# A change to a kernel

A Trainium2 kernel in raw Bass. Each change is traced through the code before it is run; then its result is given, and at the end why.

## The inputs

From the reference program:

~~~python
D_MODEL = 2048
BATCH = 1
SEQ = 256
DEPTH = 2
DEC_BATCH = 8
DEC_SEQ = 1
PAST_LEN = 2048
PAGE_SIZE = 128
N_EVEN = (DEPTH + 1) // 2
N_ODD = DEPTH // 2
N_HEADS = 16
HEAD_DIM = 96
KV_HEADS = 4
HPG = N_HEADS // KV_HEADS
ATT_W = N_HEADS * HEAD_DIM
KVW = 2 * KV_HEADS * HEAD_DIM
CMP_BLOCK = 32
SEL_BLOCK = 64
SEL_RATIO = SEL_BLOCK // CMP_BLOCK
TOP_K = 16
WINDOW = 512
SEL_QBLK = 32
WIN_QBLK = 128
ROPE_THETA = 10000.0
SCALE = HEAD_DIM ** -0.5
FORCE = 1e9
NEG = -1e30
CONV_CH = D_MODEL // 4
CONV_W = 31
POOL_CH = D_MODEL // 4
POOL_WINDOWS = (2, 4, 8, 16)
POOL_GROUPS = len(POOL_WINDOWS)
POOL_GC = POOL_CH // POOL_GROUPS
POOL_STATE = max(POOL_WINDOWS) - 1
SGU_CH = D_MODEL - POOL_CH
SGU_GROUPS = 4
SGU_GC = SGU_CH // SGU_GROUPS
CHUNK = 128
D_FF = 4 * D_MODEL
ALPHA = (2 * DEPTH) ** 0.25
BETA = (8 * DEPTH) ** -0.25
LN_EPS = 1e-5
EVEN_IN = ATT_W + 3 * KVW + 3 * N_HEADS + 2 * CONV_CH
EVEN_CAT = ATT_W + CONV_CH
ODD_IN = POOL_CH + 2 * SGU_CH
~~~

The reference program's inputs, by name, type and shape:

~~~text
x_prompt: float32 [1, 256, 2048]
x_sample: float32 [8, 1, 2048]
cache_cmp_kv: float32 [1, 160, 128, 2, 4, 96]
cache_sel_kv: float32 [1, 160, 128, 2, 4, 96]
cache_win_kv: float32 [1, 8, 512, 2, 4, 96]
state_conv: float32 [1, 8, 30, 512]
state_pool: float32 [1, 8, 15, 512]
page_table: int32 [8, 16]
w_in_even: float32 [1, 2048, 4912]
w_out_even: float32 [1, 2048, 2048]
cmp_pe_k: float32 [1, 32, 96]
cmp_pe_v: float32 [1, 32, 96]
cmp_w_k: float32 [1, 96, 96]
cmp_w_v: float32 [1, 96, 96]
conv_w: float32 [1, 31, 512]
conv_b: float32 [1, 512]
conv_ln_g: float32 [1, 512]
conv_ln_b: float32 [1, 512]
w_in_odd: float32 [1, 2048, 3584]
w_out_odd: float32 [1, 2048, 2048]
pool_w: float32 [1, 4, 128, 128]
pool_scale: float32 [1, 512]
sgu_ln_g: float32 [1, 1536]
sgu_ln_b: float32 [1, 1536]
sgu_w: float32 [1, 4, 128, 128]
sgu_b: float32 [1, 4, 128]
mlp_w1: float32 [2, 2048, 8192]
mlp_w2: float32 [2, 8192, 2048]
ln_mix_g: float32 [2, 2048]
ln_mix_b: float32 [2, 2048]
ln_ffn_g: float32 [2, 2048]
ln_ffn_b: float32 [2, 2048]
~~~

## The kernel

This version passes the check below. Parts that the changes do not touch are left out, as marked.

~~~python
import numpy as np
import concourse.bass as bass
from concourse import mybir
from concourse.alu_op_type import AluOpType as ALU
from contextlib import ExitStack
from collections import namedtuple
from itertools import islice
F32 = mybir.dt.float32
F32R = mybir.dt.float32r
I32 = mybir.dt.int32
ACT = mybir.ActivationFunctionType
AX = mybir.AxisListType
D = 2048
SEQ = 256
NB = 8
NT = SEQ + NB
KT = D // 128
HEADS, HD, KVH = 16, 96, 4
HPG = HEADS // KVH
ATT = HEADS * HD
KVW = 2 * KVH * HD
KW = KVH * HD
PAGES = 16
NCB = 64
CONV_W = 31
# ... lines 26 to 32 left out
G_EIN, G_EOUT, G_MLP0, G_OIN, G_OOUT, G_MLP1, G_END = 0, 10, 14, 46, 53, 57, 89
PIECE = 4 * 512
CONST = dict(ident=128, ones=128, gsum=128, blkz=64, cosp=96, sinp=96, coss=48, sins=48, causal=256,
             cmpadd=16, cmpmul=16, tril=128, poolr=64, rmask=8, pick=160, hsel=4, strip=4)
PARAM = dict(ln=8 * 16, cw=4 * CONV_W, cb=4, clg=4, clb=4, psc=4, wck=HD, wcv=HD)
# ... lines 38 to 45 left out
SEMS = """const_in x_in x_hi x_ready raw0 raw1 raw2 raw3 hi_ready lo_ready piece_done bank_done bank_free
pg0 pg1 pg2 pg3 ptab_in page_ready page_reduced pg_evac sum_mm sum_copied ck_mm ck_copied tok_pair tok_copied ts_ready ts_copied
gate_tr gate_copied conv_in rows_mm rows_copied rope_done kv_rot q_tr qz_done cmp_mm cmp_p cmp_gs pick_done imp_read lift_done pc_tr pc_copied
# ... lines 49 to 55 stand in the diff
win_out odd_in pin_done u_done gelu_v vtr vcopied vn_done wst_done mix_mm mix_ev pool_d pool_mm sgs_tr sgs_done
std_in std_out padded stored x_out dve_step act_step""".split()
Semaphores = namedtuple("Semaphores", SEMS)
def build(nc, io):
    with ExitStack() as ctx:
        base = nc.sbuf_base + (-nc.sbuf_base) % 32
        room = (nc.sbuf_usable_end - base) // 128 * 128 - 128
        ctx.enter_context(nc.sbuf_tensor("whole_buffer", [128, room // 4], F32))
        class Region:
            def __init__(self, start, end):
                self.next, self.end, self.at = start, end, {}
            def __call__(self, name, shape, dt=F32):
# ... lines 68 to 70 left out
                self.at[name] = self.next
                self.next += size + (-size) % 32
                assert self.next <= self.end, (name, "over by", self.next - self.end)
                return nc.alloc_sbuf_tensor_at(name, shape, dt, offset=base + self.at[name])
        new = Region(0, room)
        const = new("const", [128, NCONST])
        param = new("param", [128, NPARAM])
        x = new("x", [128, KT, NT])
        stage = new("stage", [128, 4, NT])
        mean = new("mean", [128, NT])
        rstd = new("rstd", [128, NT])
        wraw = new("wraw", [128, 4, PIECE])
        region_c = new.next
        whi = new("whi", [128, 2, PIECE], F32R)
        wlo = new("wlo", [128, 2, PIECE], F32R)
        region_b = new.next
# ... lines 87 to 98 left out
        hg = a("hg", [128, 5, NT])
# ... lines 100 to 116 left out
        sumk = nc.alloc_sbuf_tensor_at("sumk", [HD, 4 * NCB], F32, offset=base + new.at["rstd"])
        unew = nc.alloc_sbuf_tensor_at("unew", [128, 4, NB], F32, offset=base + new.at["mean"])
        swin = nc.alloc_sbuf_tensor_at("swin", [128, 512], F32, offset=base + early.at["rtmp"])
        late = Region(a.at["page"] + 4 * KVW * 4, a.at["page"] + 8 * KVW * 4)
        uext = late("uext", [128, 4, SEQ + CONV_W - 1])
        usx = late("usx", [128, 4, NB, CONV_W])
        rows = late("rows", [128, 6, HD])
        rt = late("rt", [128, NB * CONV_W])
        orow = late("orow", [128, HD])
        small = Region(new.at["rstd"], new.at["rstd"] + 1024)
# ... lines 127 to 132 left out
        srow = b("srow", [128, 2112])
        pts = b("pts", [128, PAGES, 128])
        cprod = b("cprod", [128, 2, KVW])
        pc = b("pc", [128, 2, 16, 8])
        pct = b("pct", [128, 2, 128])
        sumr = b("sumr", [HD, KVH, 32])
        cvblk = b("cvblk", [128, KW])
        otmp = b("otmp", [128, KW])
        sump = b("sump", [HD, 32])
        ckp = b("ckp", [HD, 32])
        cmpa = nc.alloc_sbuf_tensor_at("cmpa", [128, 32, 32], F32, offset=base + b.at["srow"])
        cmpb = nc.alloc_sbuf_tensor_at("cmpb", [128, 32, 32], F32, offset=base + b.at["srow"] + 4096)
        tri = nc.alloc_sbuf_tensor_at("tri", [128, 32, 32], F32, offset=base + b.at["pts"])
        cvb = nc.alloc_sbuf_tensor_at("cvb", [NCB, 2, KW], F32, offset=base + b.at["pts"] + 4096)
        st_q = nc.alloc_sbuf_tensor_at("st_q", [128, 2, HPG, HD], F32, offset=base + b.at["cprod"])
# ... lines 148 to 153 stand in the diff
        pp0 = c2("pp0", [128, 512])
        ktp = c2("ktp", [HD, 2, 2, SEQ])
        ptp = c2("ptp", [128, 2, 512])
# ... lines 157 to 159 left out
        ocs = hg[0:HD, 4, 0:128]
        psums = nc.alloc_sbuf_tensor_at("psums", [128, KW], F32, offset=base + a.at["hg"] + NT * 4)
        stp = hg[:, 4, 136:264]
# ... lines 163 to 170 left out
        pext = o("pext", [128, 4, 15 + SEQ])
        psx = o("psx", [128, 4, NB, 16])
# ... lines 173 to 182 left out
        w1s = o("w1s", [128, SEQ + 15])
        w2s = o("w2s", [128, SEQ + 15])
        w3s = o("w3s", [128, NB])
        psa = ctx.enter_context(nc.psum_tensor("psa", [128, 4, 512], F32))
# ... lines 187 to 190 left out
        kin = [s.k0, s.k1, s.k2, s.k3]
        kin_p = [s.kq0, s.kq1, s.kq2, s.kq3]
        vin_p = [s.vq0, s.vq1, s.vq2, s.vq3, s.vq4]
        vin = [s.v0, s.v1, s.v2, s.v3, s.v4]
        def C(name, lo=0, hi=None, parts=128):
            return const[0:parts, OFF[name] + lo:OFF[name] + (CONST[name] if hi is None else hi)]
        def Pm(name, lo=0, hi=None, parts=128):
            return param[0:parts, POFF[name] + lo:POFF[name] + (PARAM[name] if hi is None else hi)]
        ident = C("ident")
# ... lines 200 to 207 left out
        def _(sp):
            def weights(G, p):
                if not (isinstance(G, int) and G == 0):
                    sp.wait_ge(s.lo_ready, 4 * G + p - 3)
                sp.dma_start(wraw[:, p, :], io.w[bass.ds(G, 1), p].rearrange("a q n -> q (a n)")).then_inc(raw[p], 16)
            def pages(j, r):
                ids = [sp.value_load(ptab[0:1, bass.ds(j * PAGES + 2 * r + q, 1)], min_val=0, max_val=io.cmp.shape[0] - 1)
                       for q in range(2)]
                if not (isinstance(j, int) and j == 0 and r < 4):
                    sp.wait_ge(s.page_reduced, j * 16 + 2 * r - 6)
                for q in range(2):
                    sp.dma_start(page[:, 2 * (r % 4) + q, :], io.cmp[bass.ds(ids[q], 1)].rearrange("a q n -> q (a n)"))\
                        .then_inc(pg[r % 4], 16)
            sp.dma_start(x[:].rearrange("p k t -> p (k t)"), io.x).then_inc(s.x_in, 16)
            for p in range(4):
                weights(0, p)
            sp.wait_ge(s.ptab_in, 16)
# ... lines 225 to 228 left out
            with sp.Fori(1, NB) as j:
# ... lines 230 to 235 left out
            def page_id(r, q):
                return sp.value_load(ptab[0:1, PAGES * r + q:PAGES * r + q + 1], min_val=0, max_val=io.cmp.shape[0] - 1)
            for u in range(40):
                if u < 4:
                    sp.wait_ge(s.lo_ready, 4 * (G_EOUT - 1) + u + 1)
# ... lines 241 to 247 stand in the diff
                    i = page_id(r, 4 * c + q)
                    sp.dma_start(kbuf[:, u % 4, q, :], io.selk[bass.ds(i, 1)].rearrange("a d n -> d (a n)")).then_inc(kin[u % 4], 16)
            for u in range(40):
                if u < 5:
                    sp.wait_ge(s.k_used, (37, 38, 39, 39, 40)[u])
# ... lines 253 to 265 stand in the diff
            with sp.Fori(G_EOUT + 1, G_END) as G:
                for p in range(4):
                    weights(G, p)
            for i in range(4):
                sp.wait_ge(s.ln_x, 3 * KT + 4 * i + 4)
                sp.dma_start(io.o_x[:, 4 * i * NT:(4 * i + 4) * NT], x[:, 4 * i:4 * i + 4, :].rearrange("p k t -> p (k t)"))\
                    .then_inc(s.x_out, 16)
            sp.wait_ge(s.x_out, 64)
        @block.gpsimd
        def _(pool):
            pool.dma_start(ptab[:], io.ptab).then_inc(s.ptab_in, 16)
            pool.dma_start(const[:], io.const).then_inc(s.const_in, 16)
            pool.dma_start(param[:], io.param).then_inc(s.const_in, 16)
# ... lines 279 to 286 stand in the diff
                pool.dma_start(bass.AP(io.o_kv_s.tensor, 128 * n, [[3 * KVW, NB], [512, m], [1, 128]]),
                               tsam[32 * n + 24:32 * n + 32, 3:3 + m, :]).then_inc(s.stored, 16)
            pool.wait_ge(s.rope_done, 1)
            pool.dma_start(io.o_rot[0], rows[:, 2, :]).then_inc(s.stored, 16)
            pool.dma_start(io.o_rot[1], rows[:, 3, :]).then_inc(s.stored, 16)
            pool.wait_ge(s.bank_done, 4 * G_EOUT)
            pool.dma_start(tri[:].rearrange("p a b -> p (a b)"), io.tri).then_inc(s.tri_in, 16)
            pool.wait_ge(s.kv_rot, 2)
            pool.wait_ge(s.tok_copied, 15)
# ... lines 296 to 301 stand in the diff
                pool.dma_start(kbuf[:, u % 4, 3, :], io.selk[bass.ds(i, 1)].rearrange("a d n -> d (a n)")).then_inc(kin_p[u % 4], 16)
            for u in range(8, 40):
# ... lines 304 to 322 stand in the diff
            pool.dma_start(lng[:], bass.AP(io.sgulg.tensor, 0, [[0, 128], [1, 1536]])).then_inc(s.odd_in, 16)
            pool.dma_start(lnb[:], bass.AP(io.sgulb.tensor, 0, [[0, 128], [1, 1536]])).then_inc(s.odd_in, 16)
# ... lines 325 to 336 stand in the diff
            mm = nc.tensor.matmul
            def group(G, hi, lo, xbase=None, hooks=None):
                nt = tiles(G)
                for p in range(4):
# ... lines 341 to 343 left out
                    for n in range(nt):
                        if p == 0 and not (isinstance(G, int) and G == 0):
                            pe.wait_ge(s.bank_free, 4 * G - 3 + n)
                        for kk in range(4):
# ... lines 348 to 351 left out
                            mm(out, wh, hi[:, k, :], start=(k == 0), stop=False)
                            mm(out, wh, lo[:, k, :], start=False, stop=False)
                            last = mm(out, wl, hi[:, k, :], start=False, stop=(k == KT - 1))
# ... lines 355 to 395 left out
            def compress_keys(j):
                pe.wait_ge(s.sum_copied, j)
                mm(psm[0:HD, 3, 0:256], Pm("wck", parts=HD), sumk[:], start=True, stop=True).then_inc(s.ck_mm, 1)
# ... lines 399 to 417 left out
            def gates():
# ... lines 419 to 422 left out
                mm(psm[0:32, 0, 96:144], hg[0:48, 4, NT - 32:NT], ident[0:48, 0:48], start=True, stop=True).then_inc(s.gate_tr, 1)
# ... lines 424 to 462 left out
            def query_hooks(p, n):
# ... lines 464 to 479 left out
                if p == 3:
                    pe.wait_ge(s.lift_done, 1)
                    pe.wait_ge(s.rows_copied, 1)
                    mm(psm[:, 1, 0:NCB], C("gsum"), plift[:], start=True, stop=True).then_inc(s.cmp_gs, 1)
                    nc.tensor.transpose(psm[0:NCB, 2, 0:128], pcmp[:], ident).then_inc(s.pc_tr, 1)
            group(9, xhi, xlo, None, query_hooks)
            def keys(u):
                c, r = divmod(u, 8)
                pe.wait_ge(kin[u % 4], k_landed(u))
# ... lines 489 to 492 left out
                if r == 0:
                    if c < 2:
                        pe.wait_ge(s.bank_free, 4 * (G_EOUT - 1) + c + 1)
                    else:
                        pe.wait_ge(s.k_evac, c - 1)
                for g in range(KVH):
                    last = mm(psa[32 * g:32 * g + 32, c % 2, :], qzr[:, r, 32 * g:32 * g + 32],
                              kbuf[:, u % 4, :, g * 128:(g + 1) * 128], start=(r == 0), stop=(r == NB - 1))
                last.then_inc(s.k_used, 1)
            def values(u):
                pe.wait_ge(vin[u % 5], v_landed(u))
                if u >= 8:
                    pe.wait_ge(vin_p[u % 5], 16 * (u // 5 - (0 if u % 5 > 2 else 1)))
# ... lines 506 to 513 left out
                    pe.wait_ge(s.o_half, phase - 1)
                if u >= 8 and r == 0:
                    pe.wait_ge(s.t_cp, sel_event + c + 1)
                bank = psm[:, 3, :] if phase % 2 == 0 else psa[:, 1, :]
                d = HD * (r % 4)
                for q in range(4):
                    for g in range(KVH):
                        p_t = ptw[:, q, 32 * g:32 * g + 32] if u < 8 else pts[:, 4 * c + q, 32 * g:32 * g + 32]
                        last = mm(bank[32 * g:32 * g + 32, d:d + HD], p_t, vbuf[:, u % 5, q, g * HD:(g + 1) * HD],
                                  start=(q == 0 and c == 0), stop=(q == 3 and (u < 8 or c == 3)), skip_group_check=True)
                last.then_inc(s.v_used, 1)
            key_units, value_units = iter(range(40)), iter(range(40))
            flips = {"n": 0}
            def flip_bank():
                if flips["n"] >= 2:
                    pe.wait_ge(s.t_cp, flips["n"] - 1)
# ... lines 530 to 533 left out
            def flip_queries(g, t, src):
                out = flip_bank()
                for h in range(HPG):
                    last = nc.tensor.transpose(out[0:HD, 128 * h:128 * h + 128], src[:, h * HD:(h + 1) * HD], ident)
                flipped(last)
            def plain_queries(g):
                for t in range(2):
                    flip_queries(g, t, tok[:, t, Q0 + g * KW:Q0 + (g + 1) * KW])
# ... lines 542 to 545 left out
            def prompt_keys(g):
                out = flip_bank()
                for kind, off in enumerate((KS0, KWN0)):
                    for t in range(2):
                        last = nc.tensor.transpose(out[0:HD, 256 * kind + 128 * t:256 * kind + 128 * t + 128],
                                                   tok[:, t, off + g * HD:off + (g + 1) * HD], ident)
                flipped(last)
            def block_scores(g):
                pe.wait_ge(s.t_cp, 2 * g + 2)
                if g == 0:
                    pe.wait_ge(s.pk_copied2, 1)
                    pe.wait_ge(s.bank_free, 4 * G_EOUT)
# ... lines 558 to 624 left out
            for g in range(KVH):
                for t in range(2):
                    if g or t:
                        pe.wait_ge(s.o_read, 2 * g + t)
                    mm(psm[:, 2, 0:KW], pct[32 * g:32 * g + 32, t, :], cvblk[32 * g:32 * g + 32, :], start=True, stop=True).then_inc(s.pv_mm, 1)
# ... lines 630 to 663 left out
            for i in range(26):
# ... lines 665 to 681 left out
                if i == 2:
# ... lines 683 to 685 left out
                    for n in range(4):
                        last = nc.tensor.transpose(out[:, 128 * n:128 * n + 128], swin[:, 128 * n:128 * n + 128], ident)
                    flipped(last)
                if i == 13:
                    sel_event = flips["n"]
                    for c in range(4):
# ... lines 692 to 699 stand in the diff
                    for n in range(4):
                        last = mm(psa[:, 0, 0:NT], ones, stage[:, n, :], start=(n == 0), stop=(n == 3))
                    last.then_inc(s.conv_mean, 1)
                if i == 15:
                    for n in range(4):
                        pe.wait_ge(s.conv_sq, n + 1)
                        last = mm(psa[:, 0, 0:NT], ones, hg[:, n, :], start=(n == 0), stop=(n == 3))
                    last.then_inc(s.conv_var, 1)
# ... lines 708 to 719 left out
            nc.tensor.transpose(psm[:, 0, 0:HD], ocs, ident[0:HD, 0:HD]).then_inc(s.ot_tr, 1)
# ... lines 721 to 724 left out
            for k in range(12):
                if k >= 2:
                    pe.wait_ge(s.cat_src, k - 1)
                bank = 1 + k % 2
# ... lines 729 to 735 left out
            def mean_hook(L):
                def hook(p, n):
                    if p == 0 and n == 3:
                        pe.wait_ge(s.ln_sum, L + 1)
                        mm(psm[:, 0, 0:NT], ones, s1[:], start=True, stop=True).then_inc(s.ln_mean, 1)
                return hook
            def norm(L):
# ... lines 743 to 748 left out
                mm(psm[:, 1, 0:NT], ones, sq[:, KT - 1, :], start=False, stop=True).then_inc(s.ln_tot, 1)
# ... lines 750 to 792 left out
            for g in range(4):
# ... lines 794 to 796 left out
                mm(psm[:, 3, 0:NT], pw[:, g, :], stage[:, g, :], start=True, stop=True).then_inc(s.pool_mm, 1)
# ... lines 798 to 816 left out
        def _(act):
            A = nc.scalar.activation
            def split(G, p):
# ... lines 820 to 827 left out
                A(whi[:, p % 2, :], wraw[:, p, :], ACT.Copy).then_inc(s.hi_ready, 1)
# ... lines 829 to 841 left out
            def page_out(j):
# ... lines 843 to 845 left out
                A(psums[:], psm[:, 2, 0:KW], ACT.Copy).then_inc(s.pg_evac, 1)
# ... lines 847 to 862 left out
            def ts_copy(j):
                act.wait_ge(s.ts_ready, j)
                A(tsam[:, bass.ds(j - 1, 1), :], psm[:, 1, 0:128].rearrange("p (a n) -> p a n", a=1), ACT.Copy).then_inc(s.ts_copied, 1)
# ... lines 866 to 884 left out
            A(hg[0:48, 4, :], psa[0:48, 2, 0:NT], ACT.Sigmoid).then_inc(s.bank_free, 1)
            def glu_a(n, bank, G):
                act.wait_ge(s.bank_done, 4 * G + bank + 1)
                A(uext[:, n, CONV_W - 1:], psa[:, bank, 0:SEQ], ACT.Copy).then_inc(s.act_step, 1)
# ... lines 889 to 908 left out
            A(hg[:, 0, :], psa[:, 3, 0:NT], ACT.Sigmoid).then_inc(s.bank_free, 1)
# ... lines 910 to 912 left out
            for n in range(3):
                act.wait_ge(s.bank_done, 37 + n + (n == 2))
                A(hg[:, 1 + n, :], psa[:, n, 0:NT], ACT.Sigmoid).then_inc(s.bank_free, 1 if n < 2 else 2)
# ... lines 916 to 943 left out
            for r in range(NB):
                act.wait_ge(s.cv_mm, r + 1)
                A(cvb[:, r % 2, :], psm[0:NCB, 3, 0:KW], ACT.Copy).then_inc(s.cv_copied, 1)
# ... lines 947 to 959 left out
            for i in range(25):
# ... lines 961 to 999 left out
                if i == 14:
                    for n in range(4):
                        act.wait_ge(s.conv_y, n + 1)
                        A(hg[:, n, :], stage[:, n, :], ACT.Square).then_inc(s.conv_sq, 1)
                if i == 16:
                    root(1, rstd[:])
                if i == 17:
                    for n in range(4):
                        act.wait_ge(s.conv_y, 4 + n + 1)
                        A(hg[:, n, :], stage[:, n, :], ACT.Sigmoid).then_inc(s.conv_sig, 1)
# ... lines 1010 to 1013 left out
            act.wait_ge(s.conv_z, 1)
            for i in range(4):
                A(xhi[:, 12 + i, :], stage[:, i, :], ACT.Copy).then_inc(s.cat_hi, 1)
            for i in range(12):
                cat_high(i, i)
                if i == 3:
                    act.wait_ge(s.pv_mm, 32)
                    split(G_EOUT, 0)
            split(G_EOUT, 1)
            def residual(i):
                A(yacc[:, bass.ds(4 * i, 4), :], x[:, bass.ds(4 * i, 4), :], ACT.Copy, scale=ALPHA).then_inc(s.y_init, 1)
            def first_groups(G0, n):
                later(G0)
                act.wait_ge(s.stored, 16 * n)
                for i in range(4):
                    residual(i)
                split(G0 + 1, 0)
                split(G0 + 1, 1)
                with act.Fori(G0 + 1, G0 + 3) as G:
# ... lines 1033 to 1039 stand in the diff
                for i in range(3):
                    act.wait_ge(s.ln_cent, 4 * L + i + 1)
                    A(sq[:, 4 * i:4 * i + 4, :], yacc[:, 4 * i:4 * i + 4, :], ACT.Square).then_inc(s.ln_sq, 1)
                if L < 3:
# ... lines 1044 to 1058 left out
            def hidden(G0, f, hb, start=False):
                with act.Fori(0, 4) as g:
# ... lines 1061 to 1066 left out
                    for n in range(5):
# ... lines 1068 to 1074 left out
                        if n >= 1:
                            act.wait_ge(s.sq_done, hb - 1 + 4 * m + n)
                            A(hhi[:, bass.ds(4 * g + n - 1, 1), :], stage[:, n - 1:n, :], ACT.Copy).then_inc(s.hh_done, 1)
# ... lines 1078 to 1092 left out
                    split(G + 1, 1)
                norm(L)
            norm(0)
# ... lines 1096 to 1102 stand in the diff
                A(pext[:, n, 15:], psa[:, n, 0:SEQ], ACT.Copy).then_inc(s.pin_done, 1)
                A(psx[:, n, :, 15:16], psa[:, n, SEQ:NT].rearrange("p (b a) -> p b a", a=1), ACT.Copy).then_inc(s.bank_free, 1)
            split(G_OIN + 1, 1)
            with act.Fori(0, 3) as g:
# ... lines 1107 to 1109 left out
                for n in range(4):
                    act.wait_ge(s.bank_done, 4 * G + n + 1)
                    A(ub[:, bass.ds(4 * g + n, 1), :], psa[:, n:n + 1, 0:NT], ACT.Gelu_apprx_tanh).then_inc(s.bank_free, 1)
# ... lines 1113 to 1122 left out
                split(G + 1, 1)
            root(4, bst[:, 0:8, 7])
            root(5, bst[0:NB, 8:12, 7])
# ... lines 1126 to 1132 stand in the diff
        def _(dve):
            V = nc.vector
            steps = {"n": 0, "roots": 0}
# ... lines 1136 to 1140 left out
            def step(ins):
                steps["n"] += 1
                ins.then_inc(s.dve_step, 1)
                dve.wait_ge(s.dve_step, steps["n"])
            def split(G, p):
                dve.wait_ge(s.hi_ready, 4 * G + p + 1)
                V.tensor_tensor(wlo[:, p % 2, :], wraw[:, p, :], whi[:, p % 2, :].bitcast(F32), ALU.subtract).then_inc(s.lo_ready, 1)
# ... lines 1148 to 1153 left out
            def page_scale(j, r):
                dve.wait_ge(pg[r % 4], j * 64 + 32 * (r // 4 + 1))
                for q in range(2):
                    v = page[:, (2 * r + q) % 8, :].rearrange("p (a g d) -> p a g d", a=2, g=KVH)
                    V.tensor_tensor(v, v, bc(pe_rep[:].rearrange("p a (g d) -> p a g d", g=1), 128, 2, KVH, HD), ALU.mult)\
                        .then_inc(s.page_ready, 1)
            def tok_copy(j, half):
                dve.wait_ge(s.tok_pair, 2 * j - 1 + half)
                dst = tok[:, :, bass.ds((j - 1) * 512 + 256 * half, 256)].rearrange("p t (n c) -> p n t c", n=2)
                V.tensor_copy(dst, psm[:, 0, :].rearrange("p (n t c) -> p n t c", n=2, t=2)).then_inc(s.tok_copied, 1)
            def ck_copy(j):
                dve.wait_ge(s.ck_mm, j)
                V.tensor_copy(ckt[:, bass.ds(j - 1, 1), :], psm[0:HD, 3, 0:256].rearrange("p (a n) -> p a n", a=1)).then_inc(s.ck_copied, 1)
# ... lines 1167 to 1238 left out
            def spread(q, n):
                zflat = q[:].rearrange("p a b -> p (a b)")
                dst = bass.AP(zflat.tensor, zflat.offset, [list(zflat.ap[0]), [32, KVH], [132, NB], [1, 4]])
                V.tensor_copy(dst, psm[0:HD, 0, 128 * n:128 * n + 128].rearrange("p (g a b) -> p g a b", g=KVH, b=4)).then_inc(s.qz_done, 1)
# ... lines 1243 to 1258 left out
            dve.wait_ge(s.bank_done, 4 * G_EOUT)
# ... lines 1260 to 1276 left out
            def query_rope(g):
                if g:
                    dve.wait_ge(s.t_mm, turned_event[g - 1])
                q = tok[:, :, Q0 + g * KW:Q0 + (g + 1) * KW].rearrange("p t (h d) -> p t h d", d=HD)
# ... lines 1281 to 1292 left out
            step(V.reduce_sum(st[:, 1:2], rt[:, 0:HD], AX.X))
            step(V.tensor_scalar(srow[:, 2048:2049], st[:, 1:2], SCALE, None, ALU.mult))
            step(V.tensor_tensor(rt[:, 0:HD], rows[:, 1, :], rows[:, 3, :], ALU.mult))
# ... lines 1296 to 1306 stand in the diff
                                     ALU.mult))
                step(V.reduce_sum(stage[:, n, SEQ:NT], rt[:].rearrange("p (b w) -> p b w", w=CONV_W), AX.X))
                step(V.tensor_scalar(stage[:, n, SEQ:NT], stage[:, n, SEQ:NT], Pm("cb", n, n + 1), None, ALU.add))
            tap_order = iter([(w, n) for w in range(CONV_W) for n in range(4)])
            def taps(m):
                for w, n in islice(tap_order, m):
                    tap = Pm("cw", n * CONV_W + w, n * CONV_W + w + 1)
                    if w == 0:
                        ins = V.tensor_scalar(stage[:, n, 0:SEQ], uext[:, n, 0:SEQ], tap, Pm("cb", n, n + 1), ALU.mult, ALU.add)
                    else:
                        ins = V.scalar_tensor_tensor(stage[:, n, 0:SEQ], uext[:, n, w:w + SEQ], tap, stage[:, n, 0:SEQ],
                                                     ALU.mult, ALU.add)
                    if w == CONV_W - 1 and n == 3:
                        ins.then_inc(s.conv_sum, 1)
                    elif n == 3:
                        step(ins)
            def bank_out(c):
# ... lines 1324 to 1333 left out
                V.scalar_tensor_tensor(srow[:, 512 * n:512 * n + 512].rearrange("p (a b) -> p a b", b=64),
# ... lines 1335 to 1420 left out
            def own_rows(ph):
                dve.wait_ge(s.dve_step, steps["n"])
                dve.wait_ge(s.v_used, (4, 8, 24, 40)[ph])
                src = psm[:, 3, 0:KW] if ph % 2 == 0 else psa[:, 1, 0:KW]
# ... lines 1425 to 1440 left out
            for i in range(26):
# ... lines 1442 to 1464 left out
                if i == 14:
                    dve.wait_ge(s.conv_mean, 1)
                    step(V.tensor_scalar(mean[:], psa[:, 0, 0:NT], 1.0 / 512, None, ALU.mult))
                    for n in range(4):
                        V.tensor_tensor(stage[:, n, :], stage[:, n, :], mean[:], ALU.subtract).then_inc(s.conv_y, 1)
                    own_rows(1)
                if i == 16:
                    dve.wait_ge(s.conv_var, 1)
                    inverse_root(V.tensor_scalar(rstd[:], psa[:, 0, 0:NT], 1.0 / 512, EPS, ALU.mult, ALU.add), rstd[:])
                    for n in range(4):
                        step(V.tensor_tensor(stage[:, n, :], stage[:, n, :], rstd[:], ALU.mult))
                        V.tensor_scalar(stage[:, n, :], stage[:, n, :], Pm("clg", n, n + 1), Pm("clb", n, n + 1), ALU.mult, ALU.add)\
                            .then_inc(s.conv_y, 1)
                if i == 18:
                    for n in range(4):
                        dve.wait_ge(s.conv_sig, n + 1)
                        ins = V.tensor_tensor(stage[:, n, :], stage[:, n, :], hg[:, n, :], ALU.mult)
                    ins.then_inc(s.conv_z, 1)
# ... lines 1483 to 1588 left out
            def hidden(G0, f, hb):
                with dve.Fori(0, 4) as g:
# ... lines 1591 to 1594 left out
                    for n in range(5):
# ... lines 1596 to 1600 left out
                        if n >= 1:
                            dve.wait_ge(s.hh_done, hb - 1 + 4 * m + n)
                            V.tensor_tensor(hlo[:, bass.ds(4 * g + n - 1, 1), :], stage[:, n - 1:n, :],
                                            hhi[:, bass.ds(4 * g + n - 1, 1), :].bitcast(F32), ALU.subtract).then_inc(s.hid_ready, 1)
# ... lines 1605 to 1616 left out
            last_groups(G_EOUT, 0, 1)
# ... lines 1618 to 1629 left out
            for n in range(2):
                v_copy(n, 0)
                split(G_OIN + 5 + n, 2)
                v_copy(n, 1)
                split(G_OIN + 5 + n, 3)
                split(G_OIN + 6 + n, 0)
# ... lines 1636 to 1642 stand in the diff
                w = 2 << g
                src, n = pext[:, g, :], 1
                for lev in range(g + 1):
                    dst = (w1s, w2s)[lev % 2]
                    lo = 2 * n - 1
                    step(V.tensor_tensor(dst[:, lo:W], src[:, lo:W], src[:, lo - n:W - n], ALU.add))
                    src, n = dst, 2 * n
                step(V.tensor_tensor(stage[:, g, 0:16], src[:, 15:31], C("poolr", 16 * g, 16 * g + 16), ALU.mult))
                V.tensor_tensor(stage[:, g, 0:16], stage[:, g, 0:16], pext[:, g, 15:31], ALU.subtract)
                V.scalar_tensor_tensor(stage[:, g, 16:SEQ], src[:, 31:W], 1.0 / w, pext[:, g, 31:W], ALU.mult, ALU.subtract)
                step(V.reduce_sum(w3s[:], psx[:, g, :, 16 - w:16], AX.X))
                V.scalar_tensor_tensor(stage[:, g, SEQ:NT], w3s[:], 1.0 / w, psx[:, g, :, 15], ALU.mult, ALU.subtract)\
                    .then_inc(s.pool_d, 1)
            for i in range(12):
                n = 128 if i < 8 else NB
                src = vtok[:, i // 4, 384 * (i % 4):384 * (i % 4) + 384] if i < 8 else vsam[:, 384 * (i - 8):384 * (i - 8) + 384]
                ins = V.bn_stats(bst[0:n, i, 0:6], src)
# ... lines 1660 to 1664 left out
            for n, lo, hi in ((128, 0, 8), (NB, 8, 12)):
                inverse_root(V.tensor_scalar(bst[0:n, lo:hi, 7], bst[0:n, lo:hi, 7], EPS, None, ALU.add), bst[0:n, lo:hi, 7])
# ... lines 1667 to 1703 left out
def host_constants():
# ... lines 1705 to 1741 left out
    return c, np.ascontiguousarray(tri)
def kernel(**inputs):
    import concourse.bacc as bacc
    from concourse.bass_utils import run_bass_kernel_spmd as run
    v = {k: np.asarray(a) for k, a in inputs.items()}
    def cols(w):
        n = w.shape[1] // 512
        return w.reshape(4, 4, 128, n, 512).transpose(3, 0, 2, 1, 4).reshape(n, 4, 128, PIECE)
    def feat(a):
        return a.reshape(-1, 128).T
    we = v["w_in_even"][0]
    cut = ATT + _KV
    we = np.concatenate([we[:, :cut + 48], np.zeros((D, 80), np.float32), we[:, cut + 48:], np.zeros((D, 128), np.float32)], 1)
# ... lines 1755 to 1762 left out
    tokens = np.concatenate([v["x_prompt"][0], v["x_sample"][:, 0]], 0)
    par = np.zeros((128, NPARAM), np.float32)
    def put(name, a, rows=128):
        par[0:rows, POFF[name]:POFF[name] + PARAM[name]] = a
    put("ln", np.concatenate([feat(v[n][l]) for l in range(2) for n in ("ln_mix_g", "ln_mix_b", "ln_ffn_g", "ln_ffn_b")], 1))
    put("cw", v["conv_w"][0].T.reshape(4, 128, CONV_W).transpose(1, 0, 2).reshape(128, -1))
    put("cb", feat(v["conv_b"][0]))
    put("clg", feat(v["conv_ln_g"][0]))
    put("clb", feat(v["conv_ln_b"][0]))
# ... lines 1772 to 1777 stand in the diff
    ins = dict(
        w=np.concatenate(groups, 0),
        x=tokens.T.reshape(KT, 128, NT).transpose(1, 0, 2).reshape(128, KT * NT),
        const=const, tri=tri, param=par,
        pe=np.tile(np.concatenate([v["cmp_pe_k"][0], v["cmp_pe_v"][0]], 1), (4, 1)),
# ... lines 1783 to 1793 stand in the diff
        sgub=v["sgu_b"][0].reshape(512), sgulg=v["sgu_ln_g"][0], sgulb=v["sgu_ln_b"][0],
# ... lines 1795 to 1801 stand in the diff
                            for k, a in ins.items()},
                **{k: nc.dram_tensor(k, shape, F32, kind="ExternalOutput").ap() for k, shape in outs.items()})
    io = namedtuple("Arrays", list(dram))(**dram)
    build(nc, io)
    r = run(nc, [{"in_" + k: a for k, a in ins.items()}], core_ids=[0]).results[0]
    y = r["o_x"].reshape(128, KT, NT).transpose(2, 1, 0).reshape(NT, D)
    kv = r["o_kv_p"].reshape(SEQ, 3, 2, KVH, HD)
    kvs = r["o_kv_s"].reshape(NB, 3, 2, KVH, HD)
    rot = r["o_rot"].reshape(2, KVH, NB, HPG, HD)[:, :, :, 0].transpose(0, 2, 1, 3)
    sel_s = np.stack([rot[0], kvs[:, 1, 1]], 1)[:, None]
    win_s = np.concatenate([r["o_win"].reshape(NB, 511, 2, KVH, HD), np.stack([rot[1], kvs[:, 2, 1]], 1)[:, None]], 1)
    def chans(a):
        return np.moveaxis(a, (1, 0), (-2, -1)).reshape(a.shape[2:] + (512,))
    return (y[None, :SEQ], y[SEQ:, None],
# ... lines 1816 to 1821 stand in the diff
~~~

## The check

Each version is built for the chip and then run in the instruction-level simulator with its race detector on. The run must end, and the outputs must be finite and agree with the reference within bounds. A version can fail by a data race, a semaphore race, a deadlock, NaN or inf, wrong values, a read of memory that it has not written, or a refusal by the build. The simulator fills memory that was never written with NaN and refuses most reads of bytes that still belong to an earlier tile.

## Change 1, to the kernel above

~~~diff
--- before.py
+++ after.py
@@ -49,7 +49,7 @@
 cv_mm cv_copied ocmp_mm ocmp_copied tri_in k0 k1 k2 k3 k_used k_evac win_ready win_exp sel_ready sel_exp
 kq0 kq1 kq2 kq3 vq0 vq1 vq2 vq3 vq4 v0 v1 v2 v3 v4 v_used o_half ot_tr o_row
 ln_sum ln_mean ln_cent ln_sq ln_var ln_tot ln_part ln_norm ln_x ln_xhi y_init
-conv_sum conv_mean conv_sq conv_var conv_sig conv_y conv_z
+glu_done conv_sum conv_mean conv_sq conv_var conv_sig conv_y conv_z
 pk_prod pk_mm pk_copied pk_mm2 pk_copied2 cv_blk sc_mm sc_read gexp gcexp gp_done q_rot
 t_mm t_cp s_mm s_read s_max p_exp pv_mm o_read
 cat_src cat_hi cat_tr relu_done sq_done hh_done hid_ready
@@ -148,6 +148,7 @@
         qtmp = nc.alloc_sbuf_tensor_at("qtmp", [128, 2, 384], F32, offset=base + b.at["cprod"] + 3072)
         kbuf = nc.alloc_sbuf_tensor_at("kbuf", [HD, 4, 4, KVH * 128], F32, offset=base + new.at["wraw"])
         vbuf = nc.alloc_sbuf_tensor_at("vbuf", [128, 5, 4, KW], F32, offset=base + new.at["wraw"])
+        vrow = nc.alloc_sbuf_tensor_at("vrow", [128, 5, 2, 2 * KW], F32, offset=base + new.at["wraw"])
         c2 = Region(region_c, region_b)
         qpt = c2("qpt", [HD, 2, 8, 128])
         otok0 = c2("otok0", [128, ATT])
@@ -241,7 +242,7 @@
                 else:
                     sp.wait_ge(s.k_used, u - 3)
                 if u < 8:
-                    sp.dma_start(kbuf[:, u % 4], io.wink[u].rearrange("q d n -> d q n")).then_inc(kin[u % 4], 16)
+                    sp.dma_start(kbuf[:, u % 4].rearrange("d q n -> d (q n)"), io.wink[u]).then_inc(kin[u % 4], 16)
                     continue
                 r, c = u % 8, u // 8 - 1
                 for q in range(3):
@@ -253,13 +254,14 @@
                 else:
                     sp.wait_ge(s.v_used, u - 4)
                 if u < 8:
-                    src = io.win[u].rearrange("(q p) n -> p q n", p=128)[:, :, KW:KVW]
-                    sp.dma_start(vbuf[:, u % 5], src).then_inc(vin[u % 5], 16)
+                    sp.dma_start(vbuf[:, u % 5].rearrange("p q n -> p (q n)"), io.winv[u]).then_inc(vin[u % 5], 16)
                     continue
                 r, c = (u - 8) // 4, u % 4
                 for q in range(3):
                     i = page_id(r, 4 * c + q)
-                    sp.dma_start(vbuf[:, u % 5, q, :], io.selv[bass.ds(i, 1)].rearrange("a q n -> q (a n)")).then_inc(vin[u % 5], 16)
+                    at = 64 * (q % 2)
+                    sp.dma_start(vrow[at:at + 64, u % 5, q // 2, :], io.selv[bass.ds(i, 1)].rearrange("a q n -> q (a n)"))\
+                        .then_inc(vin[u % 5], 16)
             for p in range(4):
                 sp.wait_ge(s.v_used, 37 + p)
                 weights(10, p)
@@ -279,8 +281,7 @@
             pool.dma_start(pe_rep[:].rearrange("p a d -> p (a d)"), io.pe).then_inc(s.const_in, 16)
             pool.wait_ge(s.page_reduced, NB * PAGES)
             nc.gpsimd.memset(uext[:, :, 0:CONV_W - 1], 0.0).then_inc(s.padded, 1)
-            for c in range(4):
-                pool.dma_start(usx[:, c, :, 0:CONV_W - 1], io.stconv[:, c]).then_inc(s.conv_in, 16)
+            pool.dma_start(usx[:].rearrange("p c b w -> p (c b w)"), io.stconv).then_inc(s.conv_in, 16)
             pool.wait_ge(s.ts_copied, 8)
             for n in range(4):
                 m = 5 if n < 2 else 4
@@ -296,6 +297,10 @@
             for t in range(2):
                 pool.dma_start(io.o_kv_p[t], tok[:, t, ATT:]).then_inc(s.stored, 16)
             for u in range(8, 40):
+                if u == 20:
+                    pool.wait_ge(s.glu_done, 8)
+                    pool.dma_start(io.o_conv_p, uext[:, :, SEQ:SEQ + CONV_W - 1]).then_inc(s.stored, 16)
+                    pool.dma_start(io.o_conv_s, usx[:].rearrange("p c b w -> p (c b w)")).then_inc(s.stored, 16)
                 pool.wait_ge(s.k_used, u - 3)
                 at = PAGES * (u % 8) + 4 * (u // 8 - 1) + 3
                 i = pool.value_load(ptab[0:1, at:at + 1], min_val=0, max_val=io.cmp.shape[0] - 1)
@@ -304,19 +309,14 @@
                 pool.wait_ge(s.v_used, u - 4)
                 at = PAGES * ((u - 8) // 4) + 4 * (u % 4) + 3
                 i = pool.value_load(ptab[0:1, at:at + 1], min_val=0, max_val=io.cmp.shape[0] - 1)
-                pool.dma_start(vbuf[:, u % 5, 3, :], io.selv[bass.ds(i, 1)].rearrange("a q n -> q (a n)")).then_inc(vin_p[u % 5], 16)
-            pool.wait_ge(s.conv_z, 1)
-            pool.dma_start(io.o_conv_p, uext[:, :, SEQ:SEQ + CONV_W - 1]).then_inc(s.stored, 16)
-            for c in range(4):
-                pool.dma_start(io.o_conv_s[:, c], usx[:, c, :, 1:CONV_W]).then_inc(s.stored, 16)
+                pool.dma_start(vrow[64:128, u % 5, 1, :], io.selv[bass.ds(i, 1)].rearrange("a q n -> q (a n)")).then_inc(vin_p[u % 5], 16)
             pool.wait_ge(s.x_ready, 32)
             for r in range(NB):
                 pool.wait_ge(s.bank_done, 4 * (G_MLP0 + 1 + 3 * r))
                 pool.dma_start(io.o_win[r], io.win[r, 1:512]).then_inc(s.win_out, 16)
             pool.wait_ge(s.x_ready, 64)
             nc.gpsimd.memset(pext[:, :, 0:15], 0.0).then_inc(s.padded, 1)
-            for c in range(4):
-                pool.dma_start(psx[:, c, :, 0:15], io.stpool[:, c]).then_inc(s.odd_in, 16)
+            pool.dma_start(psx[:].rearrange("p c b w -> p (c b w)"), io.stpool).then_inc(s.odd_in, 16)
             pool.dma_start(wst[:].rearrange("p g i -> p (g i)"), io.sguw).then_inc(s.odd_in, 16)
             pool.dma_start(sgub[:].rearrange("p g i -> p (g i)"), bass.AP(io.sgub.tensor, 0, [[0, 128], [1, 512]])).then_inc(s.odd_in, 16)
             pool.dma_start(pw[:].rearrange("p g i -> p (g i)"), io.poolw).then_inc(s.odd_in, 16)
@@ -325,12 +325,11 @@
             pool.dma_start(ws0[:], io.sguw0).then_inc(s.odd_in, 16)
             pool.wait_ge(s.bank_free, 4 * (G_OIN + 1))
             pool.dma_start(io.o_pool_p, pext[:, :, SEQ:SEQ + 15]).then_inc(s.stored, 16)
-            for c in range(4):
-                pool.dma_start(io.o_pool_s[:, c], psx[:, c, :, 1:16]).then_inc(s.stored, 16)
+            pool.dma_start(io.o_pool_s, psx[:].rearrange("p c b w -> p (c b w)")).then_inc(s.stored, 16)
             pool.wait_ge(s.vn_done, 1)
             pool.dma_start(io.o_vn_p, vtok[:, 1, :]).then_inc(s.stored, 16)
             pool.dma_start(io.o_vn_s, vsam[:]).then_inc(s.stored, 16)
-            pool.wait_ge(s.stored, 16 * 20)
+            pool.wait_ge(s.stored, 16 * 14)
             pool.wait_ge(s.win_out, 16 * NB)
         @block.tensor
         def _(pe):
@@ -692,8 +691,8 @@
                         pe.wait_ge(s.sel_exp, c + 1)
                         out = flip_bank()
                         for n in range(4):
-                            last = nc.tensor.transpose(out[:, 128 * n:128 * n + 128],
-                                                       srow[:, 512 * c + 128 * n:512 * c + 128 * n + 128], ident)
+                            lo = 512 * c + 256 * (n // 2) + n % 2
+                            last = nc.tensor.transpose(out[:, 128 * n:128 * n + 128], srow[:, lo:lo + 255:2], ident)
                         flipped(last)
                     pe.wait_ge(s.conv_sum, 1)
                     pe.wait_ge(s.k_evac, 5)
@@ -1033,7 +1032,7 @@
                     later(G)
                     split(G + 1, 0)
                     split(G + 1, 1)
-            first_groups(G_EOUT, 13)
+            first_groups(G_EOUT, 10)
             def norm(L):
                 G = (G_MLP0, G_OIN, G_MLP1, G_END)[L] - 1
                 later(G)
@@ -1096,7 +1095,7 @@
             mlp(G_MLP0, 1, 1)
             later(G_OIN)
             split(G_OIN + 1, 0)
-            act.wait_ge(s.odd_in, 16 * 10)
+            act.wait_ge(s.odd_in, 16 * 7)
             act.wait_ge(s.padded, 2)
             for n in range(4):
                 act.wait_ge(s.bank_done, 4 * G_OIN + n + 1)
@@ -1126,7 +1125,7 @@
             for i in range(16):
                 act.wait_ge(s.cat_src, 12 + i + 1)
                 A(xhi[:, i, :], stage[:, i % 4, :], ACT.Copy).then_inc(s.cat_hi, 1)
-            first_groups(G_OOUT, 20)
+            first_groups(G_OOUT, 14)
             norm(2)
             mlp(G_MLP1, 3, 65)
         @block.vector
@@ -1296,11 +1295,12 @@
             step(V.reduce_sum(st[:, 2:3], rt[:, 0:HD], AX.X))
             step(V.tensor_scalar(st[:, 2:3], st[:, 2:3], SCALE, None, ALU.mult))
             dve.wait_ge(s.bank_free, 4 * G_EOUT)
-            dve.wait_ge(s.conv_in, 16 * 4)
+            dve.wait_ge(s.conv_in, 16)
             dve.wait_ge(s.padded, 1)
             for n in range(4):
-                V.tensor_tensor(uext[:, n, CONV_W - 1:], uext[:, n, CONV_W - 1:], hg[:, n, 0:SEQ], ALU.mult)
-                step(V.tensor_tensor(usx[:, n, :, CONV_W - 1], unew[:, n, :], hg[:, n, SEQ:NT], ALU.mult))
+                V.tensor_tensor(uext[:, n, CONV_W - 1:], uext[:, n, CONV_W - 1:], hg[:, n, 0:SEQ], ALU.mult).then_inc(s.glu_done, 1)
+                V.tensor_tensor(usx[:, n, :, CONV_W - 1], unew[:, n, :], hg[:, n, SEQ:NT], ALU.mult).then_inc(s.glu_done, 1)
+            dve.wait_ge(s.glu_done, 8)
             for n in range(4):
                 step(V.tensor_tensor(rt[:].rearrange("p (b w) -> p b w", w=CONV_W), usx[:, n, :, :],
                                      bc(Pm("cw", n * CONV_W, (n + 1) * CONV_W).rearrange("p (a w) -> p a w", a=1), 128, NB, CONV_W),
@@ -1636,7 +1636,7 @@
                 split(G_OIN + 6 + n, 1)
             v_copy(2, 0)
             v_copy(2, 1)
-            dve.wait_ge(s.odd_in, 16 * 10)
+            dve.wait_ge(s.odd_in, 16 * 7)
             dve.wait_ge(s.vcopied, 9)
             W = SEQ + 15
             for g in range(4):
@@ -1772,6 +1772,9 @@
     put("psc", feat(v["pool_scale"][0]))
     put("wck", v["cmp_w_k"][0], HD)
     put("wcv", v["cmp_w_v"][0], HD)
+    def spare(a, n):
+        a = np.concatenate([a, np.zeros((NB, n, 512), np.float32)], 1)
+        return a.reshape(NB, -1, 4, 128).transpose(3, 2, 0, 1)
     n_pool = v["cache_cmp_kv"].shape[1]
     sel = v["cache_sel_kv"][0]
     win = v["cache_win_kv"][0]
@@ -1783,11 +1786,12 @@
         ptab=v["page_table"].reshape(1, NB * PAGES),
         cmp=v["cache_cmp_kv"][0].reshape(n_pool, 128, KVW),
         selk=sel[:, :, 0].transpose(0, 3, 2, 1).reshape(n_pool, HD, KVH * 128),
-        selv=sel[:, :, 1].reshape(n_pool, 128, KW),
-        wink=win[:, :, 0].reshape(NB, 4, 128, KVH, HD).transpose(0, 1, 4, 3, 2).reshape(NB, 4, HD, KVH * 128),
+        selv=sel[:, :, 1].reshape(n_pool, 64, 2 * KW),
+        wink=win[:, :, 0].reshape(NB, 4, 128, KVH, HD).transpose(0, 4, 1, 3, 2).reshape(NB, HD, 4 * KVH * 128),
+        winv=win[:, :, 1].reshape(NB, 4, 128, KW).transpose(0, 2, 1, 3).reshape(NB, 128, 4 * KW),
         win=win.reshape(NB, 512, KVW),
-        stconv=v["state_conv"][0].reshape(NB, 30, 4, 128).transpose(3, 2, 0, 1),
-        stpool=v["state_pool"][0].reshape(NB, 15, 4, 128).transpose(3, 2, 0, 1),
+        stconv=spare(v["state_conv"][0], 1).reshape(128, 4 * NB * 31),
+        stpool=spare(v["state_pool"][0], 1).reshape(128, 4 * NB * 16),
         poolw=v["pool_w"][0].transpose(1, 0, 2).reshape(128, 512),
         sguw=v["sgu_w"][0].transpose(2, 0, 1).reshape(128, 512),
         sguw0=np.broadcast_to(v["sgu_w"][0][:, 0, 0], (128, 4)),
@@ -1795,7 +1799,7 @@
     )
     ins = {k: np.ascontiguousarray(a) for k, a in ins.items()}
     outs = dict(o_x=(128, KT * NT), o_kv_p=(2, 128, _KV), o_kv_s=(NB, _KV), o_rot=(2, 128, HD), o_win=(NB, 511, KVW),
-                o_conv_p=(128, 4, 30), o_conv_s=(128, 4, NB, 30), o_pool_p=(128, 4, 15), o_pool_s=(128, 4, NB, 15),
+                o_conv_p=(128, 4, 30), o_conv_s=(128, 4 * NB * 31), o_pool_p=(128, 4, 15), o_pool_s=(128, 4 * NB * 16),
                 o_vn_p=(128, 1536), o_vn_s=(NB, 1536))
     nc = bacc.Bacc("TRN2", target_bir_lowering=False, num_devices=1)
     dram = dict(**{k: nc.dram_tensor("in_" + k, a.shape, mybir.dt.from_np(a.dtype), kind="ExternalInput").ap()
@@ -1816,6 +1820,6 @@
             kv[None, None, :, 0], kvs[None, :, None, 0],
             kv[None, None, :, 1], sel_s[None],
             kv[None, None, :, 2], win_s[None],
-            chans(r["o_conv_p"])[None, None], chans(r["o_conv_s"])[None],
-            chans(r["o_pool_p"])[None, None], chans(r["o_pool_s"])[None],
+            chans(r["o_conv_p"])[None, None], chans(r["o_conv_s"].reshape(128, 4, NB, 31)[..., 1:])[None],
+            chans(r["o_pool_p"])[None, None], chans(r["o_pool_s"].reshape(128, 4, NB, 16)[..., 1:])[None],
             r["o_vn_p"][None, None], r["o_vn_s"][None, :, None])
~~~

### Trace

1. The hunks in order.
- `SEMS`: adds `glu_done`.
- `vrow`: a [128,5,2,768] view at `wraw`, over `vbuf`.
- SP keys: window load of `kbuf[:, u % 4]` from flat `io.wink[u]`.
- SP values: window load from new `io.winv[u]`; page loads go into 64-partition halves of `vrow`.
- Pool: one `usx` load; the two conv stores move to u == 20 of the key loop; page q=3 goes into `vrow[64:128, u % 5, 1, :]`; the old conv stores and the `conv_z` wait go.
- Pool: one `psx` load, one `o_pool_s` store, final `stored` wait 20 → 14.
- PE: `srow` is transposed at step 2.
- ACT: `first_groups` 13 → 10 and 20 → 14; `odd_in` 10 → 7.
- DVE: `conv_in` 4 → 1, glu increments `glu_done`, `odd_in` 10 → 7.
- Host: `spare`, `selv`, `wink`, `winv`, `stconv`, `stpool`, output shapes and slicing.

2. View size. `vrow` slot: 2*768*4 = 6144 bytes. `vbuf` slot: 4*384*4 = 6144. Five slots are 30720 bytes inside `wraw`'s 4*2048*4 = 32768. Slot s begins at the same byte under both names, so no region grows.

3. Page mapping. `selv` is [n_pool,64,768]: row p holds keys 2p and 2p+1. q=0 has `at` 0 and half 0; q=1 has `at` 64 and half 0; q=2 has `at` 0 and half 1; Pool's q=3 is partitions 64:128, half 1. The four destinations are disjoint and fill all 128 partitions and both halves. Seen as `vbuf[p, slot, q', :]`, the key within the 512-key chunk is 256*(q'//2) + 2p + q'%2; at p=64, q'=0 that is 128, the first key of page 1.
Does the probability side agree? `lo = 512 * c + 256 * (n // 2) + n % 2` with step 2 puts column lo+2p at partition p of block n. For c=0, n=0: 0,2,...,254. For c=1, n=2: 768,...,1022. For c=3, n=3: lo=1793, last column 2047, and the stop 2048 is within 2112. A stop 255 above lo at step 2 gives 128 elements. The values matmul pairs `pts[:, 4 * c + q` with `vbuf[:, u % 5, q, ...]`. The copy from the transpose bank into `pts` is left out, but the bank's block order n is unchanged. The permutation agrees on both sides.

4. Legality of the strided transpose. It is an fp32 SBUF read with partition step one row and element step 2 along the row. The Trainium skill takes partitions from dim 0 and lets later dims be element steps, so the form is allowed. Each read stays inside chunk c, which `pe.wait_ge(s.sel_exp, c + 1)` covers. Columns past 2047 are not touched.

5. Ordering of `vrow` writes. SP still waits (37,38,39,39,40) on `k_used` for u<5 and `v_used >= u-4` after. Pool waits `v_used >= u-4`. At u=8: slot 3, last used by unit 3, wait 4. At u=20: slot 0, unit 15, wait 16. At u=39: slot 4, unit 34, wait 35. Each is the previous user of the slot. SP still makes three increments of 16 per page unit and one per window unit; Pool makes one. The totals that `v_landed` and the `vin_p` wait expect are therefore unchanged.

6. Window units u<8. `winv` reshape (NB,4,128,KW) and transpose (0,2,1,3) gives partition p, block q holding key 128q+p, the same as the removed `(q p) n -> p q n` source. `wink` transpose (0,4,1,3,2) gives HD,4,KVH,128, matching d, then (q n), with n = g*128 + key. Both shapes, [96,2048] and [128,1536], equal their destinations. `io.win` remains for `o_win`.

7. `usx` load. `spare(...,1)` gives (NB,31,512) → 128,4,NB,31: 992 per partition, equal to 4*8*31. It now also writes column 30 with zero. Can that zero land over the new value? DVE waits `conv_in` 16, the full count of the only DMA, before `V.tensor_tensor(usx[:, n, :, CONV_W - 1]`. The sample input is held in `unew`, a separate area, so nothing needed is overwritten. Columns 0..29 hold the old state.

8. DVE glu. Eight instructions increment `glu_done`, and DVE waits for 8 before reading `usx` or `uext`. Formerly the steps stood there; the new wait is also a completion wait, so the same-engine read-after-write hazard in the Trainium skill's VectorE page is covered. `steps["n"]` falls by four at four removed `step` calls, and the printed waits use the running count. Whether an omitted line waits for a fixed `dve_step` value is not printed.

9. Pool at u == 20. It waits `glu_done >= 8` before page loads for u ≥ 20. Can the glu depend on those loads? The printed waits just ahead of it are `bank_free` 40, `conv_in` 16 and `padded` 1; the last two come from Pool instructions before the loop, and `bank_free` 40 follows the projection groups. Key unit 16 waits for `k_evac` 1, and `bank_out`, the evacuation helper, is defined after the glu, so its instructions are later on DVE. Thus the glu precedes the consumption of unit 16, while Pool's own `k_used >= 17` for u=20 needs unit 16 anyway. The new wait adds no cycle.

10. Data read by the early stores. `o_conv_p` reads `uext` columns 256..285, which glu updates (30 onward). `o_conv_s` reads all 31 `usx` columns: 0..29 from the load, ordered through DVE's `conv_in` wait, and 30 from glu. `glu_done` 8 covers both. Later printed DVE work (`taps`, the sample product) only reads them, so read against read is harmless. The area is reused after `first_groups` waits for `stored`.

11. Was the old `conv_z` position also protecting something? Removing it lets `stored` reach 160 before Pool's last page loads. ACT itself waits `conv_z` 1 before the cat copies. `first_groups` begins with `later(G0)`, whose body is not printed; group G_EOUT on PE comes after `values(39)` in PE order, and `values` waits `vin_p`, so its results imply Pool's `ptab` reads. SP's weight loads wait for `v_used` 37+p. Nothing printed relied on the removed wait alone.

12. Counts of `stored`: 4 (`o_kv_s`) + 2 (`o_rot`) + 2 (`o_kv_p`) = 8, plus 2 conv = 10. Then `o_pool_p`, `o_pool_s`, `o_vn_p`, `o_vn_s` = 14. The old sums were 8+5 = 13 and 13+5+2 = 20, so the same method gives the old constants. The wait for 160 cannot be met by a later increment, since `o_pool_p` waits for `bank_free` 4*(G_OIN+1), which lies beyond `first_groups(G_EOUT, ...)` on ACT.

13. `odd_in`: psx 1, wst, sgub, pw, lng, lnb, ws0 = 7; old 4+6 = 10. Both printed waits are changed. The `psx` load now writes column 15 too: ACT waits `odd_in` 112 before `A(psx[:, n, :, 15:16]`, so the copied value lands last. `o_pool_s` waits for `bank_free`, which those very copies increment. 4*8*16 = 512 matches the flat arrays.

14. Host outputs. `o_conv_s` reshaped to 128,4,NB,31 and cut `[..., 1:]` gives 30 entries, the old 1:CONV_W; the pool output gives 15, the old 1:16. `chans` receives the former shapes.

15. Weighing. Every count, permutation and handover closes. The riskiest new access is the stride-2 read of `srow` paired with `vrow`; it closes on `lo = 512 * c + 256 * (n // 2) + n % 2` against the two-keys-per-row `selv`. Next is the early conv store, closed by `pool.wait_ge(s.glu_done, 8)`. What remains is an omitted fixed count on `stored`, `odd_in` or `dve_step`. The forecast is a pass.

Verdict before the run: it passes the check (chance of passing: 88 in 100).

### Result

The version read memory that it had not written, or went out of bounds.

~~~text
RuntimeError: Attempt to read data for sbuf tensor vbuf_114 (id: 72) accessed memory that's potentially conflicting with
  - vrow_115 (line 151, 
~~~

## Trying a fix

The message, cut after "line 151,", says that a read of `vbuf_114` met bytes held by `vrow_115`, the tensor that the change allocates on line 151. `vrow` and `vbuf` both start at `wraw` with slots of 6144 bytes. Window units write through `vbuf`, but page units from u = 8 on write through `vrow`, from SP for q 0 to 2 and from Pool for q 3, while the matmul in `values` still reads `vbuf[:, u % 5, q, ...]`. Equal addresses do not make the two tensors one owner, so the semaphore order does not help. The repair has to write and read under one name. Both page loads can name the bytes as two adjacent blocks of `vbuf`, leaving the matmul and its window reads alone. `vrow` is then unused and goes.

~~~diff
--- before.py
+++ after.py
@@ -149,5 +149,4 @@
         kbuf = nc.alloc_sbuf_tensor_at("kbuf", [HD, 4, 4, KVH * 128], F32, offset=base + new.at["wraw"])
         vbuf = nc.alloc_sbuf_tensor_at("vbuf", [128, 5, 4, KW], F32, offset=base + new.at["wraw"])
-        vrow = nc.alloc_sbuf_tensor_at("vrow", [128, 5, 2, 2 * KW], F32, offset=base + new.at["wraw"])
         c2 = Region(region_c, region_b)
         qpt = c2("qpt", [HD, 2, 8, 128])
@@ -261,5 +260,6 @@
                     i = page_id(r, 4 * c + q)
                     at = 64 * (q % 2)
-                    sp.dma_start(vrow[at:at + 64, u % 5, q // 2, :], io.selv[bass.ds(i, 1)].rearrange("a q n -> q (a n)"))\
+                    half = vbuf[at:at + 64, u % 5, 2 * (q // 2):2 * (q // 2) + 2, :].rearrange("p q n -> p (q n)")
+                    sp.dma_start(half, io.selv[bass.ds(i, 1)].rearrange("a q n -> q (a n)"))\
                         .then_inc(vin[u % 5], 16)
             for p in range(4):
@@ -310,5 +310,6 @@
                 at = PAGES * ((u - 8) // 4) + 4 * (u % 4) + 3
                 i = pool.value_load(ptab[0:1, at:at + 1], min_val=0, max_val=io.cmp.shape[0] - 1)
-                pool.dma_start(vrow[64:128, u % 5, 1, :], io.selv[bass.ds(i, 1)].rearrange("a q n -> q (a n)")).then_inc(vin_p[u % 5], 16)
+                half = vbuf[64:128, u % 5, 2:4, :].rearrange("p q n -> p (q n)")
+                pool.dma_start(half, io.selv[bass.ds(i, 1)].rearrange("a q n -> q (a n)")).then_inc(vin_p[u % 5], 16)
             pool.wait_ge(s.x_ready, 32)
             for r in range(NB):
~~~

Writer and reader now share `vbuf`, and all five slots are first written whole by window units. Blocks 0:2 and 2:4 flatten to 768 contiguous elements, matching a `selv` row and the former `vrow` bytes. Page layout, DMA counts and semaphores stay the same, and no space is added. The first fault stopped the run at a page unit, so a later fault, such as an omitted `dve_step` or `stored` count, could still show. A pass is likelier. Chance of passing: 88 in 100.

The patched version passed the check.

The run bears out the cause: with both page loads under `vbuf`, the version passes; it was not run on a chip. The patch changes a name, not an address, a byte or a wait, so it quiets the check while the program does what it did before. It gives up `vrow` but keeps the two-keys-per-row layout and the 64-partition loads. No hunk of the change was tested alone.

## Why change 1 failed

The rule that decides the case comes from the check's text: most reads of bytes that still belong to an earlier tile are refused, the values matmul's among them. Before the change `io.selv` was loaded under the same name that the values matmul reads, so the rule was met.

On a chip the addresses, the data and the semaphore waits are the same under either name, so by the printed code only the checker objects (not run).

The trace in hindsight. The forecast went wrong at step 3. It wrote "Seen as `vbuf[p, slot, q', :]`" and proved that the bytes agree, then accepted the read. Step 2 had already noted that each slot "begins at the same byte under both names". Neither step asked which name the check would hold as the owner. Listing writer name and reader name for unit 8 would have shown the mismatch.

Step 5's slot waits and step 3's key permutation hold; they bear on data, not on ownership. Step 8's fall of `steps["n"]` by four is right as well. Step 15 named the pairing of `srow` with `vrow` as the riskiest access, yet closed it on layout alone. Its sentences that every handover closes and that what remains is an omitted fixed count are false: the handover from a write under `vrow` to a read under `vbuf` was still open for the check. The counts 10, 14 and 7 stand, and the patched version leaves them unchanged.

To carry over. When a change adds a second tensor name over an existing buffer, list for each range the name used by the last write and the name used by the next read; for most reads, matching bytes and semaphores do not satisfy this simulator if the names differ.
